# A change to a kernel

A Trainium2 kernel in Tile. Each change is traced through the code before it is run; then its result is given, and at the end why.

## The inputs

From the reference program:

~~~python
D_MODEL = 1024
BATCH = 1
SEQ = 512
DEPTH = 1
CHUNK = 64
N_META = 16
META_PAD = (CHUNK - N_META % CHUNK) % CHUNK
RMS_EPS = 1e-6
GLA_HEADS = 4
GLA_DK = D_MODEL // 8
GLA_DV = D_MODEL // 4
GLA_GATE_RANK = 16
GLA_GATE_NORM = 16.0
GLA_QK = GLA_HEADS * GLA_DK
GLA_VW = GLA_HEADS * GLA_DV
SSD_D_INNER = 2 * D_MODEL
SSD_HEADDIM = 64
SSD_HEADS = SSD_D_INNER // SSD_HEADDIM
SSD_GROUPS = 4
SSD_HPG = SSD_HEADS // SSD_GROUPS
SSD_STATE = 128
SSD_CONV = 4
SSD_BC = SSD_GROUPS * SSD_STATE
SSD_XBC = SSD_D_INNER + 2 * SSD_BC
PEER_HEADS = 8
PEER_N_KEYS = 128
PEER_N_EXPERTS = PEER_N_KEYS * PEER_N_KEYS
PEER_KEY_DIM = 256
PEER_HALF = PEER_KEY_DIM // 2
PEER_TOPK = 16
PEER_BLOCK = 256
IN_SPLITS = (GLA_QK, GLA_QK, GLA_VW, GLA_VW, GLA_GATE_RANK, SSD_D_INNER, SSD_XBC, SSD_HEADS, D_MODEL, D_MODEL)
IN_WIDTH = GLA_QK * 2 + GLA_VW * 2 + GLA_GATE_RANK + SSD_D_INNER + SSD_XBC + SSD_HEADS + 2 * D_MODEL
kernel_name = 'hybrid_gla_ssd_peer_streaming_block'
def setup_inputs(seed: int = 0) -> dict:
    key = jax.random.key(seed)
    ks = jax.random.split(key, 24)
    f32 = jnp.float32
    nrm = lambda k, shape, std: jax.random.normal(k, shape, f32) * std
    gain = lambda k, shape: 1.0 + 0.02 * jax.random.normal(k, shape, f32)
    Dp = DEPTH
    dt0 = jnp.exp(jax.random.uniform(ks[9], (Dp, SSD_HEADS), f32, math.log(1e-3), math.log(1e-1)))
    dt_bias = dt0 + jnp.log(-jnp.expm1(-dt0))
    a_log = jnp.log(jax.random.uniform(ks[10], (Dp, SSD_HEADS), f32, 1.0, 16.0))
    return {
        'x': nrm(ks[0], (BATCH, SEQ, D_MODEL), 1.0),
        'meta_tokens': nrm(ks[1], (N_META, D_MODEL), 1.0),
        'ln_mix_w': gain(ks[2], (Dp, D_MODEL)),
        'w_in': nrm(ks[3], (Dp, D_MODEL, IN_WIDTH), D_MODEL ** -0.5),
        'gla_w_gate2': nrm(ks[4], (Dp, GLA_GATE_RANK, GLA_QK), GLA_GATE_RANK ** -0.5),
        'gla_b_gate': nrm(ks[5], (Dp, GLA_QK), 0.1),
        'gla_norm_w': gain(ks[6], (Dp, GLA_DV)),
        'ssd_conv_w': nrm(ks[7], (Dp, SSD_CONV, SSD_XBC), SSD_CONV ** -0.5),
        'ssd_conv_b': nrm(ks[8], (Dp, SSD_XBC), 0.02),
        'ssd_dt_bias': dt_bias,
        'ssd_a_log': a_log,
        'ssd_d': gain(ks[11], (Dp, SSD_HEADS)),
        'ssd_norm_w': gain(ks[12], (Dp, SSD_D_INNER)),
        'w_up_gla': nrm(ks[13], (Dp, GLA_VW, D_MODEL), GLA_VW ** -0.5),
        'w_up_ssd': nrm(ks[14], (Dp, SSD_D_INNER, D_MODEL), SSD_D_INNER ** -0.5),
        'w_out': nrm(ks[15], (Dp, D_MODEL, D_MODEL), D_MODEL ** -0.5),
        'ln_ffn_w': gain(ks[16], (Dp, D_MODEL)),
        'peer_w_q': nrm(ks[17], (Dp, D_MODEL, PEER_HEADS * PEER_KEY_DIM), D_MODEL ** -0.5),
        'peer_sub_keys': nrm(ks[18], (Dp, PEER_HEADS, 2, PEER_N_KEYS, PEER_HALF), PEER_HALF ** -0.5),
        'peer_u': nrm(ks[19], (Dp, PEER_N_EXPERTS, D_MODEL), D_MODEL ** -0.5),
        'peer_v': nrm(ks[20], (Dp, PEER_N_EXPERTS, D_MODEL), PEER_HEADS ** -0.5),
        'ln_final_w': gain(ks[21], (D_MODEL,)),
    }
def setup_inputs(seed=0):
    import zlib
    import numpy as np
    out = dict(_drawn_inputs(seed))
    spreads = {}
    factors = {'gla_norm_w': 51.792,
     'ssd_d': 46.149,
     'ssd_norm_w': 33.472,
     'ln_final_w': 20.779,
     'ssd_conv_b': 2.875,
     'ln_ffn_w': 17.279}
    for name, (base, spread) in spreads.items():
        noise = np.random.default_rng([zlib.crc32(name.encode()), seed]).standard_normal(out[name].shape)
        drawn = base * np.exp(spread * noise) if base else spread * noise
        out[name] = __import__('jax').numpy.asarray(drawn.astype(out[name].dtype))
    for name, factor in factors.items():
        out[name] = (out[name] * factor).astype(out[name].dtype)
    return out
~~~

## The kernel

This version passes the check below. Parts that the changes do not touch are left out, as marked.

~~~python
from contextlib import ExitStack
import concourse.bass as bass
import concourse.tile as tile
from concourse import mybir
F32 = mybir.dt.float32
F32R = mybir.dt.float32r
F16 = mybir.dt.float16
I32 = mybir.dt.int32
U32 = mybir.dt.uint32
AF = mybir.ActivationFunctionType
OP = mybir.AluOpType
PSUM = bass.MemoryType.PSUM
DRAM = bass.MemoryType.DRAM
D = 1024
KC = 8
NM = 16
NT = 512
L = NM + NT
TT = 4
HL = L // 2
EPS = 1e-6
NG = 1
ND = NT - 128 * NG
TC = 32
NB = 8
GR = 255
NU = 4
NA = 33
LEAD = NA - 1
NA1 = 8
NA2 = LEAD - 3
NS0 = 13
NCA = 64
NCD = 112
NGT = 6
XLAG = 2
def spans(**widths):
    out, s = {}, 0
    for n, w in widths.items():
        out[n] = (s, s + w)
        s += w
    return out
CST0 = spans(ident=128, lnmix=8, ssdnw=16, lnffn=8)
CST1 = spans(onecol=1, ti=128, ts=128, ti16=128, ts16=128, bd=128, onab=256, tri64=64, convw=96, convb=24)
def drive(*parts):
    live = [[0, n, g] for n, g in parts]
    while live:
        p = min(live, key=lambda x: (x[0] + 1) / x[1])
        p[0] += 1
        if next(p[2], StopIteration) is StopIteration:
            live.remove(p)
def take(gen, n):
    for _ in range(n):
        yield next(gen)
def chain(*gens):
    for g in gens:
        yield from g
def body(tc, a, out):
    nc = tc.nc
    V, S, T, G = nc.vector, nc.scalar, nc.tensor, nc.gpsimd
    def act(o, i, f, **kw):
        S.activation(out=o, in_=i, func=f, **kw)
    def tt(eng, o, x, y, op):
        eng.tensor_tensor(o, x, y, op=op)
    def mm3(o, lh, ll, rh, rl, first, last):
        T.matmul(o, lh, rh, start=first, stop=False)
        T.matmul(o, lh, rl, start=False, stop=False)
        T.matmul(o, ll, rh, start=False, stop=last)
    with ExitStack() as top:
        consts = top.enter_context(tc.tile_pool(name="consts", bufs=1))
        wp = top.enter_context(tc.tile_pool(name="wp", bufs=2))
        ps_ = ExitStack()
        ps = ps_.enter_context(tc.tile_pool(name="ps", bufs=4, space=PSUM))
        dr = top.enter_context(tc.tile_pool(name="dr", bufs=1, space=DRAM))
        def acc(name):
            return ps.tile([128, 512], F32, name=name, tag="acc")
        def mps(name):
            return ps.tile([128, 512], F32, name=name, tag="m")
        def const(name, pool=None):
            t = (pool or consts).tile(list(a[name].shape), F32, name="c_" + name)
            nc.sync.dma_start(t, a[name])
            return t
        def bcast(name, n, pool):
            t = pool.tile([128, n], F32, name="c_" + name)
            nc.sync.dma_start(t, bass.AP(tensor=a[name].tensor, offset=a[name].offset, ap=[[0, 128], [1, n]]))
            return t
        def unit(src, eng=None, pool=None, nb=3):
            pool = pool or wp
            raw = pool.tile([128, 1024], F32, name="raw", bufs=nb)
            nc.sync.dma_start(raw, src)
            hi = pool.tile([128, 1024], F32R, name="whi", bufs=nb)
            lo = pool.tile([128, 1024], F32R, name="wlo", bufs=nb)
            act(hi, raw, AF.Copy)
            tt(eng or V, lo, raw, hi.bitcast(F32), OP.subtract)
            return hi, lo
        def blk(u):
            return [x.rearrange("p (k c) -> p k c", c=128) for x in u]
        def grp(u):
            return [x.rearrange("p (k c) -> p k c", c=512) for x in u]
        s0_ = ExitStack()
        s0 = s0_.enter_context(tc.tile_pool(name="s0", bufs=1, side="right"))
        xn = []
        for i in range(5):
            xt = s0.tile([128, 1024], F32, name=f"xt{i}")
# ... lines 105 to 108 left out
        mhalf = consts.tile([128, 8], F32, name="mhalf")
        V.memset(mhalf, -0.5)
        ga_d = dr.tile([128, 16, 512], F32, name="ga_d")
        yT_d = dr.tile([128, 16, 512], F32, name="yT_d")
        oT_d = dr.tile([128, 8, 512], F32, name="oT_d")
        def rstd(pool, ss, n, dim, name, eps=EPS):
            r = pool.tile([128, n], F32, name=name)
            V.tensor_scalar(r, ss, 1.0 / dim, eps, op0=OP.mult, op1=OP.add)
            tt(G, r, r, mhalf[:, 0:n], OP.pow)
            return r
        def split(src, hi, lo, scale=None):
            if scale is None:
                act(hi, src, AF.Copy)
                tt(V, lo, src, hi.bitcast(F32), OP.subtract)
            else:
                act(hi, src, AF.Copy, scale=scale)
                V.scalar_tensor_tensor(lo, src, scale, hi.bitcast(F32), op0=OP.mult, op1=OP.subtract)
        def tok(i):
            return slice(0, NM) if i == 0 else slice(NM + 128 * (i - 1), NM + 128 * i)
        def hv(x, c):
            return x.rearrange("p (h c) -> p h c", c=c)
        with ExitStack() as mix:
            fc = mix.enter_context(tc.tile_pool(name="fc", bufs=1))
# ... lines 132 to 136 left out
            mcaus = fc.tile([128, 128], I32, name="mcaus")
            nc.sync.dma_start(mcaus, a["mcaus"])
            mahead = fc.tile([128, 128], I32, name="mahead")
            nc.sync.dma_start(mahead, a["mahead"])
            hp = mix.enter_context(tc.tile_pool(name="hp", bufs=1))
            hh = hp.tile([128, KC, L], F32R, name="hh")
            hl = hp.tile([128, KC, L], F32R, name="hl")
            dt = hp.tile([128, 5, 32], F32, name="dt")
            at = hp.tile([128, 5, 32], F32, name="at")
            ac = hp.tile([128, TT, 32], F32, name="ac")
            ex = hp.tile([128, TT, 128], F32, name="ex")
            tdt = hp.tile([128, 5, 32], F32, name="tdt")
            dsk = hp.tile([128, 32], F32, name="dsk")
            mix3 = ExitStack()
            sp = mix3.enter_context(tc.tile_pool(name="sp", bufs=2))
            for i in range(5):
                n = NM if i == 0 else 128
                sq = s0.tile([128, 1024], F32, name="sq", bufs=2)
                ss = s0.tile([128, 1], F32, name="ss", bufs=5)
# ... lines 156 to 166 left out
            hm = s0.tile([128, KC, NM], F32, name="hm")
# ... lines 168 to 207 left out
            def silu2(pool, o, x):
                t = pool.tile([128, x.shape[-1]], F32, name="silu_t", bufs=1)
                act(t, x, AF.Tanh, scale=0.5)
                V.scalar_tensor_tensor(o, t, 1.0, x, op0=OP.add, op1=OP.mult)
            def conv(b, o):
                rw = sp.tile([128, L + 4], F32, name="rw")
                V.memset(rw[:, 0:3], 0.0)
                for p, sl, n in tproj(a["wxbc"][b]):
                    act(rw[:, sl.start + 3:sl.stop + 3], p[:, :n], AF.Copy)
                cv = sp.tile([128, L], F32, name="cv")
                V.tensor_scalar(cv, rw[:, 0:L], convw[:, b, 0:1], convb[:, b:b + 1], op0=OP.mult, op1=OP.add)
                for k in range(1, 4):
                    V.scalar_tensor_tensor(cv, rw[:, k:k + L], convw[:, b, k:k + 1], cv, op0=OP.mult, op1=OP.add)
                silu2(sp, o, cv)
            P_ = {}
            def bc(x, g, n=128):
                return x[:, 8 * g:8 * g + 8, None].to_broadcast([n, 8, 64])
            def sproj(g):
                BT = sp.tile([128, L], F32, name="BT")
                CT = sp.tile([128, L], F32, name="CT")
# ... lines 228 to 231 left out
                xs = (sg if g % 2 else sp).tile([128, TT, 512], F32, name="xs", bufs=1)
                xsm = sp.tile([16, 512], F32, name="xsm", bufs=1)
                def turn(b, xT):
                    p = mps("px")
                    for i in range(4):
                        T.transpose(p[:, 128 * i:128 * i + 128], xT[:, tok(i + 1)], ident)
                    act(xs[:, :, 128 * b:128 * b + 128], hv(p, 128), AF.Copy)
                    p = mps("pxm")
                    T.transpose(p[0:16, 0:128], xT[:, 0:16], ident)
                    act(xsm[:, 128 * b:128 * b + 128], p[0:16, 0:128], AF.Copy)
                x_ = []
                def z():
                    zt = sg.tile([128, TT, 512], F32, name="zt", bufs=2)
                    P_[g] = BT, CT, xs, xsm, zt
                    yield from tokproj(a["wz"], g, lambda i, p: silu2(sg, zt[:, i], p))
                z_ = z()
                for b in range(4 + XLAG):
                    if b < 4:
                        x_.append(sp.tile([128, L], F32, name="xT", bufs=XLAG + 1))
# ... lines 251 to 257 left out
            def sscan(g):
# ... lines 259 to 265 left out
                cb = sg.tile([128, TT, 64], F32, name="cb")
# ... lines 267 to 270 left out
                bt = sg.tile([128, TT, 128], F32, name="bt", bufs=2)
# ... lines 272 to 274 left out
                btm = sg.tile([16, 128], F32, name="btm", bufs=1)
                act(btm, p[0:16, 0:128], AF.Copy)
                def state(el, b_, xw, rows, old):
                    new = sg.tile([128, 512], F32, name="sS")
                    p = mps("ssp")
                    T.matmul(p, b_[rows], xw[rows], start=True, stop=True)
                    if old is None:
                        act(new, p, AF.Copy)
                    else:
                        tt(G, hv(new, 64), hv(old, 64), bc(el, g), OP.mult)
                        tt(V, new, new, p, OP.add)
                    return new
                y_ = []
                def turn(i, y):
                    p = mps("pyt")
                    for h in range(4):
                        T.transpose(p[:, 128 * h:128 * h + 128], y[:, 128 * h:128 * h + 128], ident)
                    yt = sg.tile([128, 512], F32, name="yt")
                    act(yt, p, AF.Copy)
                    nc.sync.dma_start(yT_d[:, 4 * g:4 * g + 4, 128 * i:128 * i + 128], hv(yt, 128))
                xwm = sg.tile([16, 512], F32, name="xwm", bufs=1)
# ... lines 296 to 298 left out
                for i in range(TT):
                    R = sg.tile([128, 2, 512], F32R, name="R")
# ... lines 301 to 306 left out
                    sgm = sg.tile([128, 512], F32, name="sgm")
# ... lines 308 to 316 left out
                    xw = sg.tile([128, 512], F32, name="xw")
                    tt(G, hv(xw, 64), hv(xs[:, i], 64), bc(tdt[:, i + 1], g), OP.mult)
                    xd = sg.tile([128, 512], F32, name="xd")
                    tt(G, hv(xd, 64), hv(xs[:, i], 64), bc(dsk, g), OP.mult)
                    py = mps("py")
# ... lines 322 to 332 left out
                    y = sg.tile([128, 512], F32, name="y")
# ... lines 334 to 337 left out
                    sy = sg.tile([128, 1], F32, name="sy")
# ... lines 339 to 345 left out
            def gates(n0, n1, pool, nb):
                for b in range(n0, n1):
                    (p, _, _), = tproj(a["wgate"][b], 1)
                    gr = pool.tile([128, 512], F32, name="gr", tag="t", bufs=nb)
                    act(gr, p, AF.Tanh, scale=0.5)
                    nc.sync.dma_start(ga_d[:, b], gr)
                    yield
            with ExitStack() as mix2:
                gl = mix2.enter_context(tc.tile_pool(name="gl", bufs=2))
                lgs = gl.tile([128, 5, 512], F32, name="lgs", bufs=1)
                gnw = gl.tile([128, 256], F32, name="gnw", bufs=1)
                s1 = mix2.enter_context(tc.tile_pool(name="s1", bufs=1))
# ... lines 358 to 360 left out
                def gates1():
                    gd = s1.tile([64, L], F32, name="gd")
# ... lines 363 to 365 left out
                    dr_ = s1.tile([128, 5, 32], F32, name="dr_")
# ... lines 367 to 372 left out
                    for i in range(5):
# ... lines 374 to 376 left out
                        t1 = s1.tile([128, 512], F32, name="t1")
# ... lines 378 to 383 left out
                    e = s1.tile([128, 160], F32, name="e")
# ... lines 385 to 387 left out
                    s_ = s1.tile([128, 160], F32, name="s_")
# ... lines 389 to 392 left out
                    r = s1.tile([128, 160], F32, name="r")
# ... lines 394 to 401 left out
                    ea = s1.tile([128, 32], F32, name="ea")
# ... lines 403 to 424 left out
                attz = [gl.tile([128, 512], F32, name=f"attz{j}", bufs=1) for j in range(2)]
                for z in attz:
                    G.memset(z, 0.0)
                G_ = {}
                def gproj(j):
                    kT = gl.tile([128, 2, L], F32, name="kT")
                    qT = gl.tile([128, 2, NT], F32, name="qT")
# ... lines 432 to 439 left out
                    vt = gl.tile([128, TT, 512], F32, name="vt", bufs=1)
                    vm = gl.tile([16, 512], F32, name="vm", bufs=1)
                    go = gl.tile([128, TT, 512], F32, name="go", bufs=1)
                    G_[j] = kT, qT, vt, vm, go
                    yield from tokproj(a["wv"], j, lambda i, p: act(vt[:, i], p, AF.Copy), lambda p: act(vm, p[0:16], AF.Copy))
                    def gate(i, p):
                        silu2(gl, go[:, i], p)
                        g_ = hv(go[:, i], 256)
                        tt(G, g_, g_, gnw[:, None, :].to_broadcast([128, 2, 256]), OP.mult)
                    yield from tokproj(a["wgo"], j, gate)
                def gscan(j):
                    kT, qT, vt, vm, go = G_[j]
                    def state(sc, kd, v, rows, old):
                        new = gl.tile([128, 512], F32, name="gS", bufs=2)
# ... lines 454 to 468 left out
                    km = gl.tile([128, 2, 16], F32, name="km", bufs=1)
# ... lines 470 to 474 left out
                    kdm = gl.tile([16, 2, 128], F32, name="kdm", bufs=1)
# ... lines 476 to 479 left out
                    def turn(t, osb):
                        p = mps("pot")
                        for h in range(4):
                            hs = slice(128 * h, 128 * h + 128)
                            T.transpose(p[:, hs], osb[:, hs], ident)
                        ot = gl.tile([128, 512], F32, name="ot", bufs=1)
                        act(ot, p, AF.Copy)
                        nc.sync.dma_start(oT_d[:, 4 * j:4 * j + 4, 128 * t:128 * t + 128], hv(ot, 128))
                    def sq(x, h, i):
                        return x[:, 256 * h + 128 * i:256 * h + 128 * i + 128]
                    for tp in range(2):
# ... lines 491 to 497 left out
                        eg = gl.tile([128, 512], F32, name="eg")
                        en = gl.tile([128, 512], F32, name="en", bufs=1)
                        ed = gl.tile([128, 512], F32, name="ed", bufs=1)
# ... lines 501 to 505 left out
                        qe = gl.tile([128, 512], F32, name="qe")
                        qn = gl.tile([128, 512], F32, name="qn", bufs=1)
                        ke = gl.tile([128, 512], F32, name="ke", bufs=1)
                        kn = gl.tile([128, 512], F32, name="kn", bufs=1)
# ... lines 510 to 518 left out
                        kd = gl.tile([128, 2, 2, 128], F32, name="kd")
# ... lines 520 to 528 left out
                        for i in range(2):
# ... lines 530 to 535 left out
                            so = gl.tile([128, 2], F32, name="so")
                            osb = gl.tile([128, 512], F32, name="osb", bufs=1)
# ... lines 538 to 563 left out
            sg = mix3.enter_context(tc.tile_pool(name="sg", bufs=3))
            ath = sg.tile([128, 5, 32], F32R, name="ath", bufs=1)
            atl = sg.tile([128, 5, 32], F32R, name="atl", bufs=1)
            bdr = sg.tile([128, 128], F32R, name="bdr", bufs=1)
# ... lines 568 to 576 left out
            psS = late.enter_context(tc.tile_pool(name="psS", bufs=1, space=PSUM, side="right"))
            ps = ps_.enter_context(tc.tile_pool(name="ps2", bufs=3, space=PSUM))
            pp_ = top.enter_context(tc.tile_pool(name="pp", bufs=1, side="right"))
            up_ = ExitStack()
            up4 = up_.enter_context(tc.tile_pool(name="up", bufs=1, side="right"))
            drive((NGT, gates(16 - NGT, 16, up4, 1)))
        with ExitStack() as peer:
            h2_d = dr.tile([TT, 128, 1024], F32, name="h2_d")
            W_d = dr.tile([ND // TC, 128, 128, TC], F32, name="W_d")
            hh = pp_.tile([128, KC, NT], F32R, name="hh2")
            hl = pp_.tile([128, KC, NT], F32R, name="hl2")
            hg = pp_.tile([128, NG, 1024], F32, name="hg")
            wk = pp_.tile([128, TT, 128], F32, name="wk")
            ix = pp_.tile([128, TT, 128], I32, name="ix")
            with ExitStack() as tail:
                hp = tail.enter_context(tc.tile_pool(name="hp2", bufs=1))
                sp = tail.enter_context(tc.tile_pool(name="sp2", bufs=2))
                sk = hp.tile([128, 16, 128], F32, name="sk")
                nc.sync.dma_start(sk, a["subk"])
                rk1 = hp.tile([128, 64], F32, name="rk1")
                nc.sync.dma_start(rk1, a["rank64"])
                rk = hp.tile([128, 64, 16], F16, name="rk")
                V.tensor_copy(rk, rk1[:, :, None].to_broadcast([128, 64, 16]))
                def mixed(gr):
                    tks = slice(256 * gr, 256 * gr + 256)
                    oy = [up4.tile([128, 24, 256], F32R, name=n) for n in ("oyh", "oyl")]
                    mh = up4.tile([128, KC, 256], F32R, name="mh")
                    ml = up4.tile([128, KC, 256], F32R, name="ml")
                    for k in range(0, 24, 2):
                        r = hv(up4.tile([128, 512], F32, name="r", bufs=2), 256)
                        nc.sync.dma_start(r, oT_d[:, k:k + 2, tks] if k < 8 else yT_d[:, k - 8:k - 6, tks])
                        if k < 8:
                            split(r, oy[0][:, k:k + 2], oy[1][:, k:k + 2])
                        else:
                            for e in range(2):
                                split(r[:, e], oy[0][:, k + e], oy[1][:, k + e], ssdnw[:, k + e - 8:k + e - 7])
                    for m in range(KC):
                        pp = hv(acc("pya"), 256)
                        pp = [pp[:, 0], pp[:, 1]]
                        sg_ = []
                        for j in range(2):
                            g_ = up4.tile([128, 256], F32, name=f"g{j}", bufs=2)
                            nc.sync.dma_start(g_, ga_d[:, 8 * j + m, tks])
                            sg_.append(g_)
                        for u in range(3):
                            h, l = blk(unit(a["wup"][m, u]))
                            for k in range(8):
                                kk = 8 * u + k
# ... lines 625 to 627 left out
                        t = up4.tile([128, 512], F32, name="t")[:, 0:256]
# ... lines 629 to 632 left out
                    h2 = [up4.tile([128, 1024], F32, name=f"h2{i}") for i in range(2)]
# ... lines 634 to 649 left out
                    for i in range(2):
                        t = 2 * gr + i
                        nc.sync.dma_start(h2_d[t], h2[i])
                        ss = up4.tile([128, 1], F32, name="ss", bufs=2)
                        sq = up4.tile([128, 1024], F32, name="sq")
                        hn_ = h2[i] if t >= NG else hg[:, t]
                        act(sq, h2[i], AF.Square, accum_out=ss)
                        rs = rstd(up4, ss, 1, D, f"rs2{i}")
                        V.tensor_scalar(hn_, h2[i], rs, None, op0=OP.mult)
                        hn.append(hn_)
                    for k in range(0, KC, 2):
                        p = ps.tile([128, 512], F32, name="pt2", tag="m", bufs=2)
# ... lines 662 to 665 left out
                        for e in range(2):
                            split(p[:, 256 * e:256 * e + 256], hh[:, k + e, tks], hl[:, k + e, tks], lnf[:, k + e:k + e + 1])
                    yield
                def select(gr):
                    tks = slice(256 * gr, 256 * gr + 256)
                    best = hp.tile([128, 2, 128], F32, name="best", bufs=2)
                    ex_ = hp.tile([128, 2, 128], F32, name="ex_", bufs=2)
                    for b in range(16):
                        h, l = blk(unit(a["wpq"][b], V))
                        p = psS.tile([128, 512], F32, name="pqq", bufs=1)[:, 0:256]
                        for k in range(KC):
                            mm3(p, h[:, k], l[:, k], hh[:, k, tks], hl[:, k, tks], k == 0, k == KC - 1)
                        qq = sp.tile([128, 256], F32, name="qq", bufs=2)
                        act(qq, p, AF.Copy)
                        p = psS.tile([128, 512], F32, name="psc", bufs=2)
                        for i in range(2):
                            T.matmul(p[:, 128 * i:128 * i + 128], qq[:, 128 * i:128 * i + 128], sk[:, b],
                                     start=True, stop=True)
                        sc = sp.tile([128, 2, 128], F32, name="sc", bufs=3)
                        act(sc, hv(p[:, 0:256], 128), AF.Copy)
                        half = b % 2
                        if half == 0:
                            st = sp.tile([128, 2, 2, 16], F32, name="st")
                            it = sp.tile([128, 2, 2, 16], U32, name="it")
                        w_ = sp.tile([128, 2, 128], F32, name="w_", bufs=2)
                        for i in range(2):
                            m0, m1 = st[:, half, i, 0:8], st[:, half, i, 8:16]
                            V.max(out=m0, in_=sc[:, i])
                            V.max_index(out=it[:, half, i, 0:8], in_max=m0, in_values=sc[:, i])
                            V.match_replace(out=w_[:, i], in_to_replace=m0, in_values=sc[:, i], imm_value=-3.0e38)
                            V.max(out=m1, in_=w_[:, i])
                            V.max_index(out=it[:, half, i, 8:16], in_max=m1, in_values=w_[:, i])
                        if half == 0:
                            yield
                            continue
                        h = b // 2
                        vt_ = sp.tile([128, 2, 2, 16], F16, name="vt_")
                        for e in range(2):
                            act(vt_[:, :, e], it[:, e], AF.Copy, scale=(128.0, 1.0)[e])
                        cd = sp.tile([128, 2, NCD], F32, name="cd")
                        for o, r, n, c in ((0, 0, 4, 16), (NCA, 4, 12, 4)):
                            tt(V, cd[:, :, o:o + n * c].rearrange("p t (r c) -> p t r c", c=c),
                               st[:, 0, :, r:r + n, None].to_broadcast([128, 2, n, c]),
                               st[:, 1, :, 0:c][:, :, None, :].to_broadcast([128, 2, n, c]), OP.add)
                        pos = sp.tile([128, 2, 16], U32, name="pos")
                        w2 = sp.tile([128, 2, NCD], F32, name="w2")
                        for i in range(2):
                            m0, m1 = best[:, i, 16 * h:16 * h + 8], best[:, i, 16 * h + 8:16 * h + 16]
                            V.max(out=m0, in_=cd[:, i])
                            V.max_index(out=pos[:, i, 0:8], in_max=m0, in_values=cd[:, i])
                            V.match_replace(out=w2[:, i], in_to_replace=m0, in_values=cd[:, i], imm_value=-3.0e38)
                            V.max(out=m1, in_=w2[:, i])
                            V.max_index(out=pos[:, i, 8:16], in_max=m1, in_values=w2[:, i])
                        c4 = sp.tile([128, 2, 16], U32, name="c4")
                        V.tensor_scalar(c4, pos, 3, None, op0=OP.bitwise_and)
                        c12 = sp.tile([128, 2, 16], U32, name="c12")
                        V.tensor_scalar(c12, pos, 12, None, op0=OP.bitwise_and)
                        dd = sp.tile([128, 2, 16], F32, name="dd")
                        V.scalar_tensor_tensor(dd, pos, float(NCA), c12, op0=OP.is_lt, op1=OP.mult)
                        kt = sp.tile([128, 2, 2, 16], F16, name="kt")
                        tt(V, kt[:, :, 1], dd, c4, OP.add)
                        tt(V, kt[:, :, 0], pos, kt[:, :, 1], OP.subtract)
                        eq = sp.tile([128, 64, 16], F16, name="eq")
                        e4 = eq.rearrange("p (x j) k -> p x j k", j=16)
                        V.tensor_tensor(e4, rk.rearrange("p (x j) k -> p x j k", j=16),
                                        kt.rearrange("p t e k -> p (t e) k")[:, :, None, :].to_broadcast([128, 4, 16, 16]),
                                        op=OP.is_equal)
                        tt(V, eq, eq, vt_.rearrange("p t e j -> p (t e j)")[:, :, None].to_broadcast([128, 64, 16]), OP.mult)
                        V.tensor_reduce(ex_[:, :, 16 * h:16 * h + 16], eq.rearrange("p (t j) k -> p t k j", t=2),
                                        axis=mybir.AxisListType.X, op=OP.add)
                        yield
                    ts_ = slice(2 * gr, 2 * gr + 2)
                    V.tensor_copy(ix[:, ts_], ex_)
                    bv = best.rearrange("p t (h k) -> p t h k", k=16)
                    wv = wk[:, ts_].rearrange("p t (h k) -> p t h k", k=16)
                    tt(V, wv, bv, bv[:, :, :, 0:1].to_broadcast([128, 2, 8, 16]), OP.subtract)
                    act(wk[:, ts_], wk[:, ts_], AF.Exp)
                    sm = hp.tile([128, 2, 8], F32, name="sm", bufs=2)
                    V.tensor_reduce(sm, wv, axis=mybir.AxisListType.X, op=OP.add)
                    V.reciprocal(sm, sm)
                    tt(V, wv, wv, sm[:, :, :, None].to_broadcast([128, 2, 8, 16]), OP.mult)
                drive((33, mixed(0)))
                s0 = select(0)
# ... lines 749 to 751 left out
                psa = top.enter_context(tc.tile_pool(name="psa", bufs=2, space=PSUM))
                psm = late.enter_context(tc.tile_pool(name="psm", bufs=3, space=PSUM))
                gs = peer.enter_context(tc.tile_pool(name="gs", bufs=1, side="right"))
                lp = tail.enter_context(tc.tile_pool(name="lp", bufs=1))
                lnr = lp.tile([128, 1024], F32, name="lnr")
                nc.sync.dma_start(lnr, bass.AP(tensor=a["lnffn_r"].tensor, offset=a["lnffn_r"].offset,
                                               ap=[[0, 128], [1, 1024]]))
                for t in range(NG):
                    tt(G, hg[:, t], hg[:, t], lnr, OP.mult)
                gas = {}
                wa_ = ExitStack()
                wa = wa_.enter_context(tc.tile_pool(name="wa", bufs=1, side="right"))
                def stage_a(b):
                    if b < NA2:
                        uh, ul = blk(unit(a["puT"][b], V, wa, 2))
                    else:
                        uh, ul = blk(unit(a["puT"][b], V))
                    pa = psa.tile([128, 512], F32, name="pA")[:, 0:ND]
                    ds_ = slice(128 * NG, NT)
                    for k in range(KC):
                        mm3(pa, uh[:, k], ul[:, k], hh[:, k, ds_], hl[:, k, ds_], k == 0, k == KC - 1)
                    ga = gs.tile([128, ND], F32, name="ga", bufs=NA)
                    gas[b] = ga
                    return S.activation(out=ga, in_=pa, func=AF.Gelu_apprx_tanh)
                def ahead(b0, b1):
                    for b in range(b0, b1):
                        stage_a(b)
                        yield
                drive((16 - NS0, s0))
                drive((16, select(1)), (NA1, ahead(0, NA1)))
            with tc.tile_pool(name="wg", bufs=2) as wg:
                ii = wg.tile([128, 128, 2], F16, name="ii", bufs=1)
                iof = wg.tile([128, 128], F32, name="iof", bufs=1)
                nc.sync.dma_start(iof, a["iota128"])
                V.tensor_copy(ii, iof[:, :, None].to_broadcast([128, 128, 2]))
                HB = NB // 2
                iib = ii[:, None, :, :].to_broadcast([128, HB, 128, 2])
                def wgen(i):
                    xi = wg.tile([128, 2, 128], I32, name="xi", bufs=1)
                    V.tensor_scalar(xi[:, 0], ix[:, i], 7, None, op0=OP.logical_shift_right)
                    V.tensor_scalar(xi[:, 1], ix[:, i], 127, None, op0=OP.bitwise_and)
                    xf = wg.tile([128, 2, 128], F32, name="xf", bufs=1)
                    V.tensor_copy(xf, xi)
                    p = psm.tile([128, 512], F32, name="psc", tag="w")
                    for j, z in enumerate((xf[:, 0], xf[:, 1], wk[:, i])):
                        T.transpose(p[:, 128 * j:128 * j + 128], z, ident)
                    ij = wg.tile([128, 2, 128], F16, name="ij")
                    act(ij, hv(p[:, 0:256], 128), AF.Copy)
                    wh = wg.tile([128, 2, 128], F16, name="wh")
                    act(wh[:, 0], p[:, 256:384], AF.Copy, scale=4096.0)
                    V.scalar_tensor_tensor(wh[:, 1], p[:, 256:384], 4096.0, wh[:, 0], op0=OP.mult, op1=OP.subtract)
                    for c in range(128 // TC):
                        stg = wg.tile([128, 128 * TC], F32, name="stg").rearrange("p (i t) -> p i t", t=TC)
                        for n0 in range(TC * c, TC * c + TC, NB):
                            def bn(x):
                                x = x[:, n0:n0 + NB].rearrange("p (q e) -> p q e", e=2)
                                return x[:, :, None, :].to_broadcast([128, HB, 128, 2])
                            oj = wg.tile([128, HB, 128, 2], F16, name="oj")
                            oi = wg.tile([128, HB, 128, 2], F16, name="oi")
                            oa = wg.tile([128, HB, 128, 2], F16, name="oa")
                            ob = wg.tile([128, HB, 128, 2], F16, name="ob")
                            tt(V, oi, iib, bn(ij[:, 0]), OP.is_equal)
                            tt(V, ob, oi, bn(wh[:, 1]), OP.mult)
                            tt(V, oj, iib, bn(ij[:, 1]), OP.is_equal)
                            tt(V, oa, oi, bn(wh[:, 0]), OP.mult)
                            for m0 in range(0, NB, 4):
                                p = psm.tile([128, 512], F32, name="pqq", tag="w")
                                for m in range(4):
                                    q, e = divmod(m0 + m, 2)
                                    pc = p[:, 128 * m:128 * m + 128]
                                    T.matmul(pc, oj[:, q, :, e], oa[:, q, :, e], start=True, stop=False)
                                    T.matmul(pc, oj[:, q, :, e], ob[:, q, :, e], start=False, stop=True)
                                n = n0 - TC * c + m0
                                act(stg[:, :, n:n + 4], p.rearrange("p (n i) -> p i n", n=4), AF.Copy)
                            yield
                        nc.sync.dma_start(W_d[(128 * (i - NG)) // TC + c], stg)
                drive((16 * (TT - NG), chain(*[wgen(i) for i in range(NG, TT)])), (NA2 - NA1, ahead(NA1, NA2)))
            late.close()
            wa_.close()
            gp = peer.enter_context(tc.tile_pool(name="gp", bufs=1))
            acg = gp.tile([128, NG, 128], F32, name="acg")
            hacc = gp.tile([128, NG, 1024], F32, name="hacc")
            for i in range(NG):
                nc.sync.dma_start(hacc[:, i], h2_d[i])
            def gstep(s_, after):
                i, k = divmod(s_, 256)
                tab, k = ("pu", k) if k < 128 else ("pv", k - 128)
                u = gp.tile([128, 1024], F32, name="u", bufs=NU)
                g_ = G.indirect_dma_start(out=u, out_offset=None, in_=a[tab],
                                          in_offset=bass.IndirectOffsetOnAxis(ap=ix[:, i, k:k + 1], axis=0))
                if after is not None:
                    tc.add_manual_dep(g_.ins, after.ins.name, mybir.DependencyInfo(
                        mybir.DependencyClass.Sync, mybir.DependencyReason.DATA), reason="pace")
                ac_ = acg[:, i]
                if tab == "pu":
                    scr = gp.tile([128, 1024], F32, name="scr")
                    V.scalar_tensor_tensor(scr, u, 1.0, hg[:, i], op0=OP.mult, op1=OP.mult,
                                           accum_out=ac_[:, k:k + 1])
                    if k == 127:
                        act(ac_, ac_, AF.Gelu_apprx_tanh)
                        tt(V, ac_, ac_, wk[:, i], OP.mult)
                else:
                    V.scalar_tensor_tensor(hacc[:, i], u, ac_[:, k:k + 1], hacc[:, i], op0=OP.mult, op1=OP.add)
            def final(i, h):
                sf = gp.tile([128, 1], F32, name="sf", bufs=4)
                o_ = wp.tile([128, 1024], F32, name="o_", tag="whi", bufs=3)
                act(o_, h, AF.Square, accum_out=sf)
                V.tensor_scalar(sf, sf, 1.0 / D, EPS, op0=OP.mult, op1=OP.add)
                tt(G, sf, sf, mhalf[:, 0:1], OP.pow)
                V.scalar_tensor_tensor(o_, h, sf, lnl, op0=OP.mult, op1=OP.mult)
                nc.sync.dma_start(out[128 * i:128 * i + 128], o_)
            vp = peer.enter_context(tc.tile_pool(name="vp", bufs=1))
            psv = peer.enter_context(tc.tile_pool(name="psv", bufs=1, space=PSUM))
            va = [[psv.tile([128, 512], F32, name=f"va{t}{c}") for c in range(2)] for t in range(TT - NG)]
            ns = 256 * NG
            done = 0
            WB = 128 // TC
            ghs, wbs = {}, {}
            def stage_g(b):
                if b % WB == 0:
                    wb = vp.tile([128, ND // TC, WB, TC], F32, name="wb", bufs=2)
                    nc.sync.dma_start(wb, W_d[:, :, b:b + WB].rearrange("c j i t -> j c i t"))
                    wbs[b // WB] = wb
                ga = gas.pop(b)
                V.scalar_tensor_tensor(hv(ga, TC), hv(ga, TC), 1.0 / 4096.0, wbs[b // WB][:, :, b % WB],
                                       op0=OP.mult, op1=OP.mult)
                gh = vp.tile([128, ND], F32R, name="gh", bufs=3)
                gl_ = vp.tile([128, ND], F32R, name="gl_", bufs=3)
                split(ga, gh, gl_)
                ghs[b] = gh, gl_
            def stage_v(b):
                vh, vl = unit(a["pv"][128 * b:128 * b + 128], V, vp)
                gh, gl_ = ghs.pop(b)
                for t in range(TT - NG):
                    cs = slice(128 * t, 128 * t + 128)
                    f, e = b == 0, b == 127
                    for x, y, st_, en_ in ((gh, vh, f, False), (gh, vl, False, False), (gl_, vh, False, e)):
                        for c in range(2):
                            T.matmul(va[t][c], x[:, cs], y[:, 512 * c:512 * c + 512], start=st_, stop=en_)
            for s_ in range(NA2, 128 + LEAD):
                if s_ < 128:
                    pace = stage_a(s_)
                b = s_ - LEAD
                if b < 0:
                    if s_ == NA2:
                        stage_g(0)
                    continue
                if b + 1 < 128:
                    stage_g(b + 1)
                while done < min(256, (b + 1) * GR // 100):
                    gstep(done, pace)
                    done += 1
                stage_v(b)
                if b == 126:
                    final(0, hacc[:, 0])
                if s_ == 127:
                    lnl = wp.tile([128, 1024], F32, name="lnl", tag="wlo", bufs=3)
                    nc.sync.dma_start(lnl, bass.AP(tensor=a["lnfin"].tensor, offset=a["lnfin"].offset,
                                                   ap=[[0, 128], [1, 1024]]))
                    h2 = []
                    for t in range(TT - NG):
                        h2.append(wp.tile([128, 1024], F32, name="h2f", tag="raw", bufs=3))
                        nc.sync.dma_start(h2[t], h2_d[NG + t])
            for t in range(TT - NG):
                for c in range(2):
                    vc = slice(512 * c, 512 * c + 512)
                    tt(V, h2[t][:, vc], h2[t][:, vc], va[t][c], OP.add)
                final(NG + t, h2[t])
def layout(inputs):
    import numpy as np
    f = lambda n: np.asarray(inputs[n])
    c = np.ascontiguousarray
    w = f("w_in")[0]
    cols = {}
# ... lines 926 to 930 left out
    def tb(m):
        return c(m.reshape(-1, 128, m.shape[1] // 128, 128).transpose(2, 1, 0, 3).reshape(-1, 128, m.shape[0]))
    def tg(m):
        return c(m.reshape(4, 2, 128, -1, 512).transpose(3, 0, 2, 1, 4).reshape(-1, 4, 128, 1024))
    def vec(v):
        return c(v.reshape(-1, 128).T)
# ... lines 937 to 955 left out
    wa = tb(f("w_up_gla")[0]).reshape(8, 1, 128, 1024)
# ... lines 957 to 962 left out
    r["pv"] = c(f("peer_v")[0])
    i = np.arange(128)
    same = (i[:, None] // 64) == (i[None, :] // 64)
    f4 = np.float32
    r["ident"] = np.eye(128, dtype=f4)
    r["ti"] = (same & (i[:, None] <= i[None, :])).astype(f4)
    r["ts"] = (same & (i[:, None] > i[None, :])).astype(f4)
    r["ti16"] = r["ti"] / f4(16)
    r["ts16"] = r["ts"] / f4(16)
    r["bd"] = same.astype(f4)
    r["onab"] = np.stack([np.repeat((i // 64 == k).astype(f4)[:, None], 128, 1) for k in range(2)], 1)
    j = np.arange(64)
    r["tri64"] = ((i[:, None] % 64) <= j[None, :]).astype(f4)
    oc = np.zeros((128, 1), f4)
    oc[16] = 1
    r["onecol"] = oc
    r["mcaus"] = (same & (i[:, None] <= i[None, :])).astype(np.int32)
    r["mahead"] = (same & (i[:, None] > i[None, :])).astype(np.int32)
    r["lnmix"], r["ssdnw"], r["lnffn"] = [vec(f(n)[0]) for n in ("ln_mix_w", "ssd_norm_w", "ln_ffn_w")]
    for n, t in (("cst0", CST0), ("cst1", CST1)):
        r[n] = np.concatenate([r.pop(m).reshape(128, -1) for m in t], 1)
    r["vec1"] = np.concatenate([f(n)[0] for n in ("ssd_dt_bias", "ssd_a_log", "ssd_d", "gla_norm_w")])
    rk = np.concatenate([np.arange(4) * 16, NCA + np.arange(12) * 4, np.arange(16)]).astype(f4)
    r["rank64"] = np.tile(np.concatenate([rk, rk]), (128, 1))
    r["iota128"] = np.tile(np.arange(128, dtype=f4), (128, 1))
    r["puT"] = c(f("peer_u")[0].reshape(128, 128, 8, 128).transpose(0, 3, 2, 1).reshape(128, 128, 1024))
    return {k: c(v) for k, v in r.items()}
def kernel(**inputs):
    import concourse.bacc as bacc
    from concourse.bass_utils import run_bass_kernel_spmd
    nc = bacc.Bacc("TRN2", target_bir_lowering=False, num_devices=1)
    arrays = layout(inputs)
    aps = {n: nc.dram_tensor("in_" + n, v.shape, mybir.dt.from_np(v.dtype), kind="ExternalInput").ap()
           for n, v in arrays.items()}
    out = nc.dram_tensor("out_0", (NT, D), F32, kind="ExternalOutput").ap()
    with tile.TileContext(nc) as tc:
        body(tc, aps, out)
    r = run_bass_kernel_spmd(nc, [{"in_" + n: v for n, v in arrays.items()}], core_ids=[0])
    return r.results[0]["out_0"].reshape(1, NT, D)
~~~

## The check

Each version is built for the chip and then run in the instruction-level simulator with its race detector on. The run must end, and the outputs must be finite and agree with the reference within bounds. A version can fail by a data race, a semaphore race, a deadlock, NaN or inf, wrong values, a read of memory that it has not written, or a refusal by the build. The simulator fills memory that was never written with NaN and refuses most reads of bytes that still belong to an earlier tile. Tile gives a tile its slot at its first write; tiles of one tag take their slots in the order in which the code first writes them, while other ready work may be reordered; a deadlock over slots is found when the kernel is built.

## Change 1, to the kernel above

~~~diff
--- before.py
+++ after.py
@@ -23,11 +23,11 @@
 ND = NT - 128 * NG
 TC = 32
 NB = 8
-GR = 255
+GR = 206
 NU = 4
-NA = 33
-LEAD = NA - 1
-NA1 = 8
+NA = 31
+LEAD = 48
+NA1 = 27
 NA2 = LEAD - 3
 NS0 = 13
 NCA = 64
@@ -593,10 +593,10 @@
                 sp = tail.enter_context(tc.tile_pool(name="sp2", bufs=2))
                 sk = hp.tile([128, 16, 128], F32, name="sk")
                 nc.sync.dma_start(sk, a["subk"])
-                rk1 = hp.tile([128, 64], F32, name="rk1")
-                nc.sync.dma_start(rk1, a["rank64"])
-                rk = hp.tile([128, 64, 16], F16, name="rk")
-                V.tensor_copy(rk, rk1[:, :, None].to_broadcast([128, 64, 16]))
+                rk1 = hp.tile([128, 32], F32, name="rk1")
+                nc.sync.dma_start(rk1, a["rank32"])
+                rk = hp.tile([128, 2, 16], F16, name="rk")
+                V.tensor_copy(rk.rearrange("p e j -> p (e j)"), rk1)
                 def mixed(gr):
                     tks = slice(256 * gr, 256 * gr + 256)
                     oy = [up4.tile([128, 24, 256], F32R, name=n) for n in ("oyh", "oyl")]
@@ -670,7 +670,7 @@
                     tks = slice(256 * gr, 256 * gr + 256)
                     best = hp.tile([128, 2, 128], F32, name="best", bufs=2)
                     ex_ = hp.tile([128, 2, 128], F32, name="ex_", bufs=2)
-                    for b in range(16):
+                    def score(b):
                         h, l = blk(unit(a["wpq"][b], V))
                         p = psS.tile([128, 512], F32, name="pqq", bufs=1)[:, 0:256]
                         for k in range(KC):
@@ -683,6 +683,10 @@
                                      start=True, stop=True)
                         sc = sp.tile([128, 2, 128], F32, name="sc", bufs=3)
                         act(sc, hv(p[:, 0:256], 128), AF.Copy)
+                        return sc
+                    nx = score(0)
+                    for b in range(16):
+                        sc, nx = nx, score(b + 1) if b < 15 else None
                         half = b % 2
                         if half == 0:
                             st = sp.tile([128, 2, 2, 16], F32, name="st")
@@ -722,17 +726,17 @@
                         V.tensor_scalar(c12, pos, 12, None, op0=OP.bitwise_and)
                         dd = sp.tile([128, 2, 16], F32, name="dd")
                         V.scalar_tensor_tensor(dd, pos, float(NCA), c12, op0=OP.is_lt, op1=OP.mult)
-                        kt = sp.tile([128, 2, 2, 16], F16, name="kt")
-                        tt(V, kt[:, :, 1], dd, c4, OP.add)
-                        tt(V, kt[:, :, 0], pos, kt[:, :, 1], OP.subtract)
-                        eq = sp.tile([128, 64, 16], F16, name="eq")
-                        e4 = eq.rearrange("p (x j) k -> p x j k", j=16)
-                        V.tensor_tensor(e4, rk.rearrange("p (x j) k -> p x j k", j=16),
-                                        kt.rearrange("p t e k -> p (t e) k")[:, :, None, :].to_broadcast([128, 4, 16, 16]),
+                        kt = sp.tile([128, 2, 16, 2], F16, name="kt")
+                        tt(V, kt[:, :, :, 1], dd, c4, OP.add)
+                        tt(V, kt[:, :, :, 0], pos, kt[:, :, :, 1], OP.subtract)
+                        eq = sp.tile([128, 2, 16, 32], F16, name="eq")
+                        V.tensor_tensor(eq.rearrange("p t k (e j) -> p (t k) e j", j=16),
+                                        rk[:, None].to_broadcast([128, 32, 2, 16]),
+                                        kt.rearrange("p t k e -> p (t k) e")[:, :, :, None].to_broadcast([128, 32, 2, 16]),
                                         op=OP.is_equal)
-                        tt(V, eq, eq, vt_.rearrange("p t e j -> p (t e j)")[:, :, None].to_broadcast([128, 64, 16]), OP.mult)
-                        V.tensor_reduce(ex_[:, :, 16 * h:16 * h + 16], eq.rearrange("p (t j) k -> p t k j", t=2),
-                                        axis=mybir.AxisListType.X, op=OP.add)
+                        tt(V, eq, eq, vt_.rearrange("p t e j -> p t (e j)")[:, :, None].to_broadcast([128, 2, 16, 32]),
+                           OP.mult)
+                        V.tensor_reduce(ex_[:, :, 16 * h:16 * h + 16], eq, axis=mybir.AxisListType.X, op=OP.add)
                         yield
                     ts_ = slice(2 * gr, 2 * gr + 2)
                     V.tensor_copy(ix[:, ts_], ex_)
@@ -759,23 +763,30 @@
                 for t in range(NG):
                     tt(G, hg[:, t], hg[:, t], lnr, OP.mult)
                 gas = {}
+                ga_s = dr.tile([LEAD - NA, 128, ND], F32, name="ga_s")
                 wa_ = ExitStack()
                 wa = wa_.enter_context(tc.tile_pool(name="wa", bufs=1, side="right"))
-                def stage_a(b):
-                    if b < NA2:
-                        uh, ul = blk(unit(a["puT"][b], V, wa, 2))
-                    else:
-                        uh, ul = blk(unit(a["puT"][b], V))
+                def prep_a(b):
+                    return unit(a["puT"][b], V, wa, 2) if b < NA2 else unit(a["puT"][b], V)
+                def stage_a(b, u):
+                    uh, ul = blk(u)
                     pa = psa.tile([128, 512], F32, name="pA")[:, 0:ND]
                     ds_ = slice(128 * NG, NT)
                     for k in range(KC):
                         mm3(pa, uh[:, k], ul[:, k], hh[:, k, ds_], hl[:, k, ds_], k == 0, k == KC - 1)
-                    ga = gs.tile([128, ND], F32, name="ga", bufs=NA)
-                    gas[b] = ga
-                    return S.activation(out=ga, in_=pa, func=AF.Gelu_apprx_tanh)
+                    kept = b < NA - 3 or b >= NA2
+                    ga = gs.tile([128, ND], F32, name="ga", bufs=NA) if kept else wa.tile([128, ND], F32, name="gx", bufs=3)
+                    i = S.activation(out=ga, in_=pa, func=AF.Gelu_apprx_tanh)
+                    if kept:
+                        gas[b] = ga
+                    else:
+                        G.dma_start(ga_s[b - NA + 3], ga)
+                    return i
                 def ahead(b0, b1):
+                    u = prep_a(b0)
                     for b in range(b0, b1):
-                        stage_a(b)
+                        u, w = prep_a(b + 1) if b + 1 < b1 else None, u
+                        stage_a(b, w)
                         yield
                 drive((16 - NS0, s0))
                 drive((16, select(1)), (NA1, ahead(0, NA1)))
@@ -824,7 +835,7 @@
                                 n = n0 - TC * c + m0
                                 act(stg[:, :, n:n + 4], p.rearrange("p (n i) -> p i n", n=4), AF.Copy)
                             yield
-                        nc.sync.dma_start(W_d[(128 * (i - NG)) // TC + c], stg)
+                        G.dma_start(W_d[(128 * (i - NG)) // TC + c], stg)
                 drive((16 * (TT - NG), chain(*[wgen(i) for i in range(NG, TT)])), (NA2 - NA1, ahead(NA1, NA2)))
             late.close()
             wa_.close()
@@ -877,8 +888,10 @@
                                        op0=OP.mult, op1=OP.mult)
                 gh = vp.tile([128, ND], F32R, name="gh", bufs=3)
                 gl_ = vp.tile([128, ND], F32R, name="gl_", bufs=3)
-                split(ga, gh, gl_)
+                i = S.activation(out=gh, in_=ga, func=AF.Copy)
+                tt(V, gl_, ga, gh.bitcast(F32), OP.subtract)
                 ghs[b] = gh, gl_
+                return i
             def stage_v(b):
                 vh, vl = unit(a["pv"][128 * b:128 * b + 128], V, vp)
                 gh, gl_ = ghs.pop(b)
@@ -888,23 +901,28 @@
                     for x, y, st_, en_ in ((gh, vh, f, False), (gh, vl, False, False), (gl_, vh, False, e)):
                         for c in range(2):
                             T.matmul(va[t][c], x[:, cs], y[:, 512 * c:512 * c + 512], start=st_, stop=en_)
-            for s_ in range(NA2, 128 + LEAD):
-                if s_ < 128:
-                    pace = stage_a(s_)
-                b = s_ - LEAD
-                if b < 0:
-                    if s_ == NA2:
-                        stage_g(0)
-                    continue
-                if b + 1 < 128:
-                    stage_g(b + 1)
+            def back(b):
+                if NA - 3 <= b < NA2:
+                    gas[b] = vp.tile([128, ND], F32, name="gb", bufs=2)
+                    nc.sync.dma_start(gas[b], ga_s[b - NA + 3])
+            na = NA2
+            stage_g(0)
+            for b in range(3):
+                stage_a(na, prep_a(na))
+                na += 1
+            for b in range(128):
+                back(b + 2)
+                pace = stage_g(b + 1) if b < 127 else None
+                while na < 128 and (na - LEAD) * 126 < (b + 1) * (128 - LEAD):
+                    stage_a(na, prep_a(na))
+                    na += 1
                 while done < min(256, (b + 1) * GR // 100):
                     gstep(done, pace)
                     done += 1
                 stage_v(b)
                 if b == 126:
                     final(0, hacc[:, 0])
-                if s_ == 127:
+                if b == 112:
                     lnl = wp.tile([128, 1024], F32, name="lnl", tag="wlo", bufs=3)
                     nc.sync.dma_start(lnl, bass.AP(tensor=a["lnfin"].tensor, offset=a["lnfin"].offset,
                                                    ap=[[0, 128], [1, 1024]]))
@@ -983,7 +1001,7 @@
         r[n] = np.concatenate([r.pop(m).reshape(128, -1) for m in t], 1)
     r["vec1"] = np.concatenate([f(n)[0] for n in ("ssd_dt_bias", "ssd_a_log", "ssd_d", "gla_norm_w")])
     rk = np.concatenate([np.arange(4) * 16, NCA + np.arange(12) * 4, np.arange(16)]).astype(f4)
-    r["rank64"] = np.tile(np.concatenate([rk, rk]), (128, 1))
+    r["rank32"] = np.tile(rk, (128, 1))
     r["iota128"] = np.tile(np.arange(128, dtype=f4), (128, 1))
     r["puT"] = c(f("peer_u")[0].reshape(128, 128, 8, 128).transpose(0, 3, 2, 1).reshape(128, 128, 1024))
     return {k: c(v) for k, v in r.items()}
~~~

### Trace

1. The hunks in order:
 - Constants: `GR` 206, `NA` 31, `LEAD` 48, `NA1` 27, so `NA2` = 45.
 - `rk1` becomes [128,32] and `rk` [128,2,16] F16, read from `rank32`.
 - `select`: `score(b)` is split off and runs one block ahead; it touches `pqq`, `psc`, `qq` and `sc`.
 - `kt` becomes [128,2,16,2] and `eq` [128,2,16,32], and the reduce reads `eq` directly.
 - DRAM `ga_s` has 17 blocks; `prep_a` and `stage_a` are split; tag `gx` (3 slots) in `wa`; a Pool DMA spills; `ahead` prefetches one unit.
 - The `W_d` store moves to the Pool queue.
 - `stage_g` returns its activation.
 - The main loop: `back`, tag `gb` (2 slots) in `vp`, a new schedule for `stage_a`, and the `lnl`/`h2f` loads at `b == 112`.
 - `layout`: `rank64` becomes `rank32`.

2. Ranks. `rk` in `layout` is 4+12+16 = 32 values, tiled to [128,32], which matches `rk1`. The copy writes e=0 as row starts 0,16,32,48,64,68..108 and e=1 as 0..15. The largest, 108, is exact in F16.

3. Is the `eq` algebra unchanged? `kt[...,1]` is the column and `kt[...,0]` is pos minus the column. The compare covers (t k), e, j: partition plus three free dims on every operand. `vt_` as (e j) is 32 values for each t, broadcast over k, so the order matches `eq`'s last dim. Each slot sums one match of e=0 (128·index, at most 16256, exact in F16) and one of e=1 into F32 `ex_`. The values are the same.

4. `score` ahead: `score(b+1)` is written before `sc` of block b is read. Two `sc` tiles are live against three slots. `qq` and PSUM `pqq`/`psc` are consumed inside `score` itself, so no slot waits on a later reader. `w_`, `st` and `it` keep their order. At b=15 `nx` is None and is never used.

5. `ahead`: `prep_a(b+1)` precedes `stage_a(b,w)`. With `nb=2`, two hi/lo pairs are live. The third pair, prep(b+2), comes after stage_a(b) in the code, so its slot frees. The first call covers 0..26 and the second 27..44; `prep_a(27)` is made inside the second. All of 0..44 go through `wa`, which is closed only afterwards.

6. Spill indices. `kept` is b<28 or b>=45. Blocks 28..44 write `ga_s[b - NA + 3]`, indices 0..16, and `LEAD - NA` = 17 blocks, in bounds. `back` reads the same index for 28<=b<45. The write goes by `G.dma_start`, the read by `nc.sync.dma_start`. The Trainium skill's DMA page says neither queue order nor engine orders a read after a write, so a semaphore is needed; `ga_s` is a tile of pool `dr`, whose accesses Tile tracks and synchronises. The same covers `W_d` stored by Pool.

7. `gb` slots: `back(28)` runs at b=26, `back(29)` at b=27, then `stage_g(28)` at b=27; `back(30)` at b=28 takes the slot of 28, whose readers are already in the code. At the end, `back(44)` is at b=42 and `stage_g(44)` at b=43. Each `gas[b]` is set before its pop.

8. `ga` slots, 31. Before the loop: 28 kept, minus block 0, plus 45, 46, 47 gives 30. At b=0, `stage_g(1)` frees one and `na` 48 (0 < 80) adds one: 30. At b=26, (na-48)·126 < 2160 gives na=66; 28 are freed, so 66-45 = 21 live. From b=27 to 43 nothing of tag `ga` is freed: at b=43, 3520/126 = 27.9 gives na=76, so 31 live. At b=44, `stage_g(45)` frees one first and na=77: 31. At b=45, na=78 and two are freed: 31. Afterwards one leaves per trip and about 0.63 enters. It fits exactly.

9. Is each ga ready for `stage_g`? After b=123, 9920/126 = 78.7 gives na=127; after b=124, 10000/126 = 79.4 gives na=128. `stage_g(127)` runs at b=126. This closes.

10. Gather pace: at b=124, 125·206//100 = 257, so all 256 steps are in the code. `pace` is None only at b=127, when `done` is 256. `final(0)` at b=126 comes after the last gather.

11. Space in the `wg` phase, bytes per partition: `pp` 40960, `gs` 31·1536 = 47616, `wa` 24576+4608 = 29184, `wp` 36864, `wg` 512+512+1024+1024+1024+1024+32768+16384 = 54272; the sum is 208896. Constants that are visible add about 672 (`cst0` 640, `mhalf` 32), 209568 against about 212,800. The main loop: 40960+47616+36864, `gp` about 25104, `vp` 36864+3072+9216+3072 = 52224; 202768. Both fit by the printed lines.

12. The late loads. Formerly `if s_ == 127:` stood after `stage_a(127)`, the last user of `wp`'s `raw`. Now the condition is `if b == 112:`. Where is `na` then? 113·80 = 9040; 71·126 = 8946 is below it, 72·126 = 9072 is not, so na=120. Blocks 120..127 are still to come, the first at b=113 (9120 > 9072). Their `prep_a` takes `unit(a["puT"][b], V)`, pool `wp`, `name="raw"`, bufs=3.

13. The loads write `h2f` with `tag="raw", bufs=3` for `TT - NG` = 3 tiles. They share the tag with `unit`'s `raw`, and first writes follow code order. The three `h2f` tiles therefore take all three slots ahead of `raw` for block 120. When do they release? Their readers are `tt(V, h2[t][:, vc], ..., va[t][c], OP.add)` and `final(NG + t, h2[t])`, after the loop.

14. Can those readers run without block 120? `va[t][c]` is finished by the matmuls of `stage_v(127)`. Those need `gh` of 127, hence `ga` of 127, hence `prep_a(127)`, which needs a `raw` slot; `stage_v(120)` likewise needs `ga` 120. The `tt` also follows `stage_v(120)`'s writes of the same bank. So raw(120) waits for `h2f`, `h2f` for `va`, and `va` for raw(120): a cycle. Could another pool serve the request? `stage_v` uses `vp`, but `prep_a` for b>=45 does not. No slot is spare.

15. Other tags there: `lnl` holds one of three `wlo` slots from b=112 and would leave two; `o_` at b=126 follows the last `whi` of `stage_a`. Neither is a cycle by itself.

16. Weighing: the cycle in steps 12 to 14 holds on every schedule, as it comes from code order within one tag, and slot deadlocks are found at build. Space and operands close, and no value fault was found. The forecast is a deadlock over `wp`'s `raw` slots, reported when the kernel is built.

Verdict before the run: it deadlocks (chance of passing: 3 in 100).

### Result

The version deadlocked.

~~~text
DeadlockException: Deadlock detected!
Tile raw_20332 (needed by I-20333, InstDMACopy from kernel.py::90) is waiting for a slot of tag 'raw' (without tag= or offset=, a tile's tag is its name) of pool 'wp' (bufs=3); all of that tag's slots are held by h2f_20321, h2f_20323, h2f_20325.
Tile whi_20976 (needed by I-20978, InstActivation from kernel.py::62) is waiting for a slot of tag 'whi' (without tag= or offset=, a tile's tag is its name) of pool 'vp' (bufs=3); all of that tag's slots are held by whi_20791, whi_20863, whi_20935.
Tile raw_21099 (needed by I-21100, InstDMACopy from kernel.py::90) is waiting for a slot of tag 'raw' (without tag= or offset=, a tile's tag is its name) of pool 'vp' (bufs=3); all of that tag's slots are held by raw_20974, raw_21041, raw_21070.
If the tiles on a line above must be live at the same time, raise bufs= for their tag or give some of them another tag.
  line 1016, in kernel: with tile.TileContext(nc) as tc:
~~~

## Trying a fix

Steps 12 to 14 found this: `raw_20332` is block 120's tile, and `h2f_20321`, `h2f_20323` and `h2f_20325` hold `wp`'s three slots. The `vp` lines follow from stalled `stage_v`. The load must follow `stage_a(127)` at b=124, yet precede `final(0)`, which reads `lnl` at b=126.

~~~diff
--- before.py
+++ after.py
@@ -923,5 +923,5 @@
                 if b == 126:
                     final(0, hacc[:, 0])
-                if b == 112:
+                if b == 124:
                     lnl = wp.tile([128, 1024], F32, name="lnl", tag="wlo", bufs=3)
                     nc.sync.dma_start(lnl, bass.AP(tensor=a["lnfin"].tensor, offset=a["lnfin"].offset,
~~~

At b=124 the bound is 125·80 = 10000 and 79·126 = 9954, so block 127 is written first and no later `raw`, `whi` or `wlo` of `prep_a` queues behind `h2f` or `lnl`. Space is unchanged. The main risk is a fault that the deadlock hid, such as a race in the spill or the Pool stores; `ga` fits its 31 slots exactly. A pass is likely. Chance of passing: 86 in 100.

The patched version passed the check.

The run confirms the cure; the patched version was not run on a chip. The `h2f` and `lnl` loads keep their form but come twelve trips later, which gives up that lead. "yet precede `final(0)`" binds the `lnl` load alone: the `h2f` loads could stand after the loop. Likewise "must follow `stage_a(127)`" binds the `h2f` loads alone: `lnl` holds one of three `wlo` slots and leaves two for `prep_a`, so by the slot rule its load could have stayed at `b == 112`. The other hunks passed together, so none is proven alone.

## Why change 1 failed

Tiles of one tag take their slots in the order of their first writes in the code, a rule given with the check. Tiles that borrow all of a tag's slots until the loop's end therefore belong after the tag's last tile that the loop needs. Before the change, `if s_ == 127:` stood after `stage_a(127)` in the same trip, so no later `raw` of `wp` stood behind them.

On a chip. The build stops while the instructions are being ordered, so no program exists and nothing reaches a chip.

The trace in hindsight. Steps 12 to 14 decided it, and they hold. Step 11 is wrong about `vp`: `wb` is 12·4·32 floats, 6144 bytes, so its two slots take 12288 and not 3072. `vp` is then 61440 and the main-loop sum about 212,100, or about 212,770 with the visible constants, against about 212,800. It still fits, but closely; three more slots for `h2f` under a tag of its own, 12288 bytes, would not. The recount agrees on 31 live `ga` tiles at b = 43, 44 and 45, 17 `ga_s` blocks, 257 at b = 124, and 209568 bytes in the `wg` phase. Step 6 leans on Tile ordering the DRAM tile's accesses. The patched version keeps the `ga`, `gb`, `ga_s`, `score` and space changes and passed, so those doubts are settled for the check. The run showed no second fault.

To carry over. When a loop is rescheduled and late tiles borrow a tag with all of its `bufs`, compute on which trip the tag's last ordinary user is issued, and check that the borrowing tiles are written after it if their readers wait for the loop's end.
